# A change to a kernel

A Trainium2 kernel in Tile. Each change is traced through the code before it is run; then its result is given, and at the end why.

## The inputs

From the reference program:

~~~python
D_MODEL = 2048
BATCH = 1
SEQ = 512
DEPTH = 1
CHUNK = 64
D_MIX = D_MODEL
D_A = D_MIX // 2
D_B = D_MIX - D_A
GROUP_DIM = 64
N_GROUPS_A = D_A // GROUP_DIM
N_GROUPS_B = D_B // GROUP_DIM
CONV_A_WIDTH = 3
CONV_B_WIDTH = 31
D_IN = 3 * D_A + 2 * D_B
D_FF = 4 * D_MODEL
EPS = 1e-6
kernel_name = "hybrid_shortconv_conformer_conv_block"
_drawn_inputs = setup_inputs
def setup_inputs(seed: int = 0) -> dict:
    key = jax.random.key(seed)
    ks = jax.random.split(key, 16)
    f32 = jnp.float32
    def normal(k, shape, scale):
        return jax.random.normal(k, shape, f32) * scale
    def gain(k, n):
        return jnp.ones((DEPTH, n), f32) + normal(k, (DEPTH, n), 0.02)
    return {
        "x": normal(ks[0], (BATCH, SEQ, D_MODEL), 1.0),
        "mix_pre_gain": gain(ks[1], D_MODEL),
        "w_in": normal(ks[2], (DEPTH, D_MODEL, D_IN), D_MODEL ** -0.5),
        "conv_a_w": normal(ks[3], (DEPTH, CONV_A_WIDTH, D_A), CONV_A_WIDTH ** -0.5),
        "conv_b_w": normal(ks[4], (DEPTH, CONV_B_WIDTH, D_B), CONV_B_WIDTH ** -0.5),
        "conv_b_bias": normal(ks[5], (DEPTH, D_B), 0.02),
        "ln_b_gain": gain(ks[6], D_B),
        "ln_b_bias": normal(ks[7], (DEPTH, D_B), 0.02),
        "w_out": normal(ks[8], (DEPTH, D_MIX, D_MODEL), D_MIX ** -0.5),
        "mix_post_gain": gain(ks[9], D_MODEL),
        "mlp_pre_gain": gain(ks[10], D_MODEL),
        "w_up": normal(ks[11], (DEPTH, D_MODEL, D_FF), D_MODEL ** -0.5),
        "w_down": normal(ks[12], (DEPTH, D_FF, D_MODEL), D_FF ** -0.5),
        "mlp_post_gain": gain(ks[13], D_MODEL),
    }
def setup_inputs(seed=0):
    import zlib
    import numpy as np
    out = dict(_drawn_inputs(seed))
    spreads = {}
    factors = {'conv_b_bias': 3.24,
     'ln_b_gain': 5.826,
     'ln_b_bias': 7.285,
     'mix_post_gain': 3.732,
     'mlp_pre_gain': 13.362,
     'mlp_post_gain': 17.156}
    for name, (base, spread) in spreads.items():
        noise = np.random.default_rng([zlib.crc32(name.encode()), seed]).standard_normal(out[name].shape)
        drawn = base * np.exp(spread * noise) if base else spread * noise
        out[name] = __import__('jax').numpy.asarray(drawn.astype(out[name].dtype))
    for name, factor in factors.items():
        out[name] = (out[name] * factor).astype(out[name].dtype)
    return out
~~~

## The kernel

This version passes the check below.

~~~python
from collections import deque
from contextlib import ExitStack
import concourse.bass as bass
import concourse.tile as tile
from concourse import mybir
from concourse._compat import with_exitstack
F32 = mybir.dt.float32
F32R = mybir.dt.float32r
AF = mybir.ActivationFunctionType
ALU = mybir.AluOpType
P = 128
S = 512
TOK = S // 2
D = 2048
DA = 1024
FF = 8192
EPS = 1e-6
KT = D // P
HALF = KT // 2
WCOLS = HALF * P
TAPS_A = 3
TAPS_B = 31
NB = DA // P
N_UP = FF // P
CHUNK = HALF
N_CHUNK = N_UP // CHUNK
START = 4
UP_PLAIN = 8
MT_B, MT_C, MT_V, MT_VAL, MT_GATE = (i * NB for i in range(5))
_PAR = {}
_at = 0
for _name, _n in (
    ("mix_pre_gain", KT),
    ("conv_a_w", TAPS_A * NB),
    ("conv_b_w", TAPS_B * NB),
    ("conv_b_bias", NB),
    ("ln_b_gain", NB),
    ("ln_b_bias", NB),
    ("mix_post_gain", KT),
    ("mlp_pre_gain", KT),
    ("mlp_post_gain", KT),
):
    _PAR[_name] = _at
    _at += _n
N_PAR = _at
@with_exitstack
def encoder_block(ctx: ExitStack, tc: tile.TileContext, x, par, w_in, w_out, w_up, w_down, out):
    nc = tc.nc
    pool = lambda name, bufs, **kw: ctx.enter_context(tc.tile_pool(name=name, bufs=bufs, **kw))
    const = pool("const", 1)
    stats = pool("stats", 2)
    tmp = pool("tmp", 9)
    raws = pool("raws", 6)
    slots = pool("slots", 42)
    psum = pool("psum", 7, space=bass.MemoryType.PSUM)
    psum_stat = pool("psum_stat", 1, space=bass.MemoryType.PSUM)
    dram = pool("dram", 1, space=bass.MemoryType.DRAM)
    ctx.enter_context(tc.manual_schedule())
    serial = iter(range(1 << 20))
    new = lambda p, shape, dt, tag: p.tile(shape, dt, name=f"{tag}_{next(serial)}", tag=tag)
    scratch = lambda cols=S: new(tmp, [P, cols], F32, "tmp")
    slot = lambda shape, dt=F32: new(slots, shape, dt, "slot")
    bank = lambda cols=S: new(psum, [P, cols], F32, "bank")
    par_sb = const.tile([P, N_PAR], F32, name="par_sb")
    nc.scalar.dma_start(par_sb, par)
    col = lambda name, i: par_sb[:, _PAR[name] + i : _PAR[name] + i + 1]
    ones = const.tile([P, P], F32, name="ones")
    nc.gpsimd.memset(ones, 1.0)
    eps = const.tile([P, 1], F32, name="eps")
    nc.gpsimd.memset(eps, EPS)
    def split(value, hi, lo, gain=None):
        if gain is None:
            nc.scalar.activation(hi, value, AF.Copy)
            nc.vector.tensor_tensor(lo, value, hi.bitcast(F32), op=ALU.subtract)
        else:
            nc.scalar.activation(hi, value, AF.Copy, scale=gain)
            nc.vector.scalar_tensor_tensor(
                out=lo, in0=value, scalar=gain, in1=hi.bitcast(F32), op0=ALU.mult, op1=ALU.subtract
            )
    def split_pair(value, gain=None):
        t = slot([P, 2, S], F32R)
        split(value, t[:, 0, :], t[:, 1, :], gain)
        return t
    class Stationary:
        AHEAD = 6
        def __init__(self):
            self.sources, self.raw, self.jobs, self.high, self.parts = [], [], [], [], []
            self.taken = 0
        def source(self, ap):
            self.sources.append(ap)
            return len(self.sources) - 1
        def load(self, upto):
            while len(self.raw) < min(upto, len(self.sources)):
                t = new(raws, [P, WCOLS], F32, "raw")
                nc.sync.dma_start(t, self.sources[len(self.raw)])
                self.raw.append(t)
        def get(self, n):
            self.load(n + 1)
            return self.raw[n]
        def plain(self, ap):
            n = self.source(ap)
            self.jobs.append((lambda: self.get(n), n + 1))
        def strassen(self, l11, l12, l21, l22):
            n11, n21, n22, n12 = (self.source(a) for a in (l11, l21, l22, l12))
            s = {}
            def add(name, a, b, op=ALU.subtract):
                s[name] = slot([P, WCOLS])
                nc.vector.tensor_tensor(s[name], a, b, op=op)
            def p1():
                return self.get(n11)
            def p6():
                add("s1", self.get(n21), self.get(n22), ALU.add)
                add("s2", s["s1"], self.get(n11))
                return s["s2"]
            def p5():
                return s["s1"]
            def p2():
                return self.get(n12)
            def p7():
                add("s3", self.get(n11), self.get(n21))
                return s["s3"]
            def p4():
                add("s4", self.get(n12), s["s2"])
                return self.get(n22)
            def p3():
                return s["s4"]
            first = n11
            self.jobs += [
                (p1, 0), (p6, 0), (p5, 0), (p2, 0), (p7, first + 2), (p4, first + 4), (p3, first + 4)
            ]
        def prepare(self, upto):
            upto = min(upto, len(self.jobs))
            while len(self.parts) < upto:
                while len(self.high) < min(len(self.parts) + 2, len(self.jobs)):
                    value = self.jobs[len(self.high)][0]()
                    hi = slot([P, WCOLS], F32R)
                    nc.scalar.activation(hi, value, AF.Copy)
                    self.high.append((value, hi))
                value, hi = self.high[len(self.parts)]
                lo = slot([P, WCOLS], F32R)
                nc.vector.tensor_tensor(lo, value, hi.bitcast(F32), op=ALU.subtract)
                done = self.jobs[len(self.parts)][1]
                if done:
                    self.load(done + self.AHEAD)
                self.parts.append((hi, lo))
        def take(self, n, ahead):
            first = self.taken
            self.taken += n
            self.prepare(self.taken + ahead)
            got = self.parts[first : first + n]
            self.parts[first : first + n] = [None] * n
            return got
    W = Stationary()
    halves = lambda w: [w[:, h * WCOLS : (h + 1) * WCOLS] for h in range(2)]
    def plain_tiles(w, order, group=0):
        for h in range(2):
            for m in order[:group]:
                W.plain(halves(w[m])[h])
        for m in order[group:]:
            for h in halves(w[m]):
                W.plain(h)
    short = deque((j, m + j) for j in range(NB) for m in (MT_C, MT_V, MT_B))
    in_plan = []
    for j in range(NB):
        in_plan += [("b", j, MT_GATE + j), ("b", j, MT_VAL + j)]
        if j > 0:
            in_plan += [("a", *short.popleft()) for _ in range(2)]
    in_plan += [("a", *s) for s in short]
    plain_tiles(w_in, [m for _, _, m in in_plan], START)
    plain_tiles(w_out, list(range(KT)), START)
    plain_tiles(w_up, list(range(UP_PLAIN)), START)
    for m in range(UP_PLAIN, N_UP, 2):
        W.strassen(*halves(w_up[m]), *halves(w_up[m + 1]))
    for c in range(N_CHUNK - 1):
        for m in range(KT):
            W.plain(w_down[c, m])
    for _ in range(2):
        for m in range(KT):
            W.plain(w_down[N_CHUNK - 1, m])
    def products(ps, blocks, first=True, last=True):
        todo = []
        for (shi, slo), (mhi, mlo) in blocks:
            todo += [(shi, mlo), (slo, mhi)]
        todo += [(shi, mhi) for (shi, _), (mhi, _) in blocks]
        for n, (s, m) in enumerate(todo):
            nc.tensor.matmul(ps, s, m, start=first and n == 0, stop=last and n == len(todo) - 1)
    def block(part, b):
        return tuple(w[:, b * P : (b + 1) * P] for w in part)
    def both(pair, cols=slice(0, S)):
        return pair[:, 0, cols], pair[:, 1, cols]
    def full_tile(parts, moving):
        ps = bank()
        products(ps, [(block(parts[k // HALF], k % HALF), both(moving[k])) for k in range(KT)])
        return ps
    def k_major(n, make_moving):
        pss = [bank() for _ in range(n)]
        for k in range(KT):
            h, b = divmod(k, HALF)
            if b == 0:
                parts = W.take(n, 0)
            mhi, mlo = both(make_moving(k))
            for ps, part in zip(pss, parts):
                hi, lo = block(part, b)
                nc.tensor.matmul(ps, hi, mlo, start=k == 0, stop=False)
                nc.tensor.matmul(ps, lo, mhi, start=False, stop=False)
                nc.tensor.matmul(ps, hi, mhi, start=False, stop=k == KT - 1)
        return pss
    def column_sums(tiles, cols=S):
        ps = new(psum_stat, [P, S], F32, "sums")
        for n, t in enumerate(tiles):
            nc.tensor.matmul(ps[:, :cols], ones, t, start=n == 0, stop=n == len(tiles) - 1)
        return ps[:, :cols]
    def inverse_root(ps, count, cols=S):
        y, v = scratch(cols), scratch(cols)
        nc.scalar.activation(y, ps, AF.Abs_reciprocal_sqrt, scale=1.0 / count, bias=eps)
        nc.vector.tensor_scalar(
            out=v, in0=ps, scalar1=1.0 / count, scalar2=EPS, op0=ALU.mult, op1=ALU.add
        )
        nc.vector.scalar_tensor_tensor(out=v, in0=v, scalar=-0.5, in1=y, op0=ALU.mult, op1=ALU.mult)
        nc.vector.tensor_tensor(v, v, y, op=ALU.mult)
        r = new(stats, [P, cols], F32, "rstd")
        nc.vector.scalar_tensor_tensor(out=r, in0=v, scalar=1.5, in1=y, op0=ALU.add, op1=ALU.mult)
        return r
    class Sum:
        def __init__(self, cols=S):
            self.total, self.cols = None, cols
        def add(self, t):
            if self.total is None:
                self.total = new(stats, [P, self.cols], F32, "sum")
                nc.gpsimd.tensor_copy(self.total, t)
            else:
                nc.gpsimd.tensor_tensor(self.total, self.total, t, op=ALU.add)
        def square(self, t):
            sq = scratch(self.cols)
            nc.scalar.activation(sq, t, AF.Square)
            return sq
        def add_square(self, t):
            self.add(self.square(t))
    background = deque()
    def pump(n):
        done = 0
        while background and done < n:
            alone, f = background[0]
            if alone and done:
                break
            background.popleft()
            f()
            done += 1
            if alone:
                break
    xs = {}
    def load_x(upto):
        for k in range(len(xs), min(upto, KT)):
            xs[k] = scratch()
            nc.sync.dma_start(xs[k], x[:, k * S : (k + 1) * S])
    x_sum = Sum()
    def mixer_input(k):
        load_x(k + 4)
        t = split_pair(xs[k], col("mix_pre_gain", k))
        x_sum.add_square(xs[k])
        u.append(t)
        return t
    load_x(1)
    W.load(2)
    load_x(2)
    u = []
    pss = k_major(START, mixer_input)
    half_par = const.tile([P, (TAPS_B + 2) * NB], F32, name="half_par")
    half = {}
    for name, at, n in (
        ("conv_b_w", 0, TAPS_B * NB), ("ln_b_gain", TAPS_B * NB, NB), ("ln_b_bias", (TAPS_B + 1) * NB, NB)
    ):
        nc.vector.tensor_scalar(
            out=half_par[:, at : at + n], in0=par_sb[:, _PAR[name] : _PAR[name] + n],
            scalar1=0.5, scalar2=None, op0=ALU.mult,
        )
        half[name] = at
    half_col = lambda name, i: half_par[:, half[name] + i : half[name] + i + 1]
    conv_b, conv_sum = [], Sum()
    norm = {}
    def glu(j, ps_gate, ps_val):
        g = slot([P, TAPS_B - 1 + S])
        nc.gpsimd.memset(g[:, : TAPS_B - 1], 0.0)
        t, v = scratch(), scratch()
        nc.vector.tensor_tensor(t, ps_gate, norm["x"], op=ALU.mult)
        nc.scalar.activation(t, t, AF.Tanh, scale=0.5)
        nc.vector.tensor_tensor(v, ps_val, norm["x"], op=ALU.mult)
        nc.vector.scalar_tensor_tensor(
            out=g[:, TAPS_B - 1 :], in0=t, scalar=1.0, in1=v, op0=ALU.add, op1=ALU.mult
        )
        if j % 2 == 0:
            norm["conv"] = slot([P, 2, S])
        acc = norm["conv"][:, j % 2, :]
        conv_b.append(acc)
        def tap(k):
            w = half_col("conv_b_w", k * NB + j)
            if k == 0:
                nc.vector.tensor_scalar(
                    out=acc, in0=g[:, :S], scalar1=w, scalar2=col("conv_b_bias", j),
                    op0=ALU.mult, op1=ALU.add,
                )
            else:
                nc.vector.scalar_tensor_tensor(
                    out=acc, in0=g[:, k : k + S], scalar=w, in1=acc, op0=ALU.mult, op1=ALU.add
                )
        for k in range(TAPS_B):
            background.append((False, lambda k=k: tap(k)))
        background.append((False, lambda: conv_sum.add(acc)))
    mixed = [None] * KT
    def short_conv(j, ps_c, ps_v, ps_b):
        r = norm["x"]
        c, v = scratch(), scratch()
        nc.vector.tensor_tensor(c, ps_c, r, op=ALU.mult)
        nc.vector.tensor_tensor(v, ps_v, r, op=ALU.mult)
        cv = slot([P, TAPS_A - 1 + S])
        nc.gpsimd.memset(cv[:, : TAPS_A - 1], 0.0)
        nc.vector.tensor_tensor(cv[:, TAPS_A - 1 :], c, v, op=ALU.mult)
        t = scratch()
        w = lambda k: col("conv_a_w", k * NB + j)
        nc.vector.tensor_scalar(out=t, in0=cv[:, :S], scalar1=w(0), scalar2=None, op0=ALU.mult)
        for k in range(1, TAPS_A):
            nc.vector.scalar_tensor_tensor(
                out=t, in0=cv[:, k : k + S], scalar=w(k), in1=t, op0=ALU.mult, op1=ALU.add
            )
        b = scratch()
        nc.vector.tensor_tensor(b, ps_b, r, op=ALU.mult)
        nc.vector.tensor_tensor(b, b, t, op=ALU.mult)
        mixed[j] = split_pair(b)
    ln_sum = Sum()
    def ln_mean():
        norm["mean"] = column_sums([conv_sum.total])
    def ln_center(j):
        t = conv_b[j]
        nc.vector.scalar_tensor_tensor(
            out=t, in0=norm["mean"], scalar=-1.0 / DA, in1=t, op0=ALU.mult, op1=ALU.add
        )
        ln_sum.add_square(t)
    def ln_var():
        norm["var"] = column_sums([ln_sum.total])
    def ln_root():
        norm["ln"] = inverse_root(norm["var"], DA)
    def ln_scale(j):
        t = conv_b[j]
        nc.vector.tensor_tensor(t, t, norm["ln"], op=ALU.mult)
        nc.scalar.activation(
            t, t, AF.Identity, scale=half_col("ln_b_gain", j), bias=half_col("ln_b_bias", j)
        )
        th = scratch()
        nc.scalar.activation(th, t, AF.Tanh)
        nc.vector.scalar_tensor_tensor(out=t, in0=th, scalar=1.0, in1=t, op0=ALU.add, op1=ALU.mult)
        mixed[NB + j] = split_pair(t)
    def layer_norm():
        background.append((True, ln_mean))
        for j in range(NB):
            background.append((False, lambda j=j: ln_center(j)))
        background.append((True, ln_var))
        background.append((False, ln_root))
        for j in range(NB):
            background.append((False, lambda j=j: ln_scale(j)))
    def x_norm():
        norm["x"] = inverse_root(column_sums([x_sum.total]), D)
    held = {"a": [], "b": []}
    evacuate = [x_norm] + [
        lambda j=j: glu(j, pss[2 * j], pss[2 * j + 1]) for j in range(START // 2)
    ]
    for n, (kind, j, m) in enumerate(in_plan[START:]):
        parts = W.take(2, 2)
        if n > 0:
            for f in evacuate:
                f()
            evacuate = []
        ps = full_tile(parts, u)
        if n == 0:
            for f in evacuate:
                f()
            evacuate = []
        held[kind].append(ps)
        if len(held[kind]) == (2 if kind == "b" else 3):
            evacuate.append(
                lambda f=glu if kind == "b" else short_conv, j=j, a=held[kind]: f(j, *a)
            )
            held[kind] = []
            if kind == "b" and j == NB - 1:
                evacuate.append(layer_norm)
        pump(9)
    last_short = evacuate
    o, o_sum = [None] * KT, Sum()
    def keep_output(m, ps):
        if m % 2 == 0:
            norm["o"] = slot([P, 2, S])
        o[m] = norm["o"][:, m % 2, :]
        nc.scalar.activation(o[m], ps, AF.Copy)
        sq = o_sum.square(ps)
        if m < KT - 1:
            o_sum.add(sq)
        return sq
    def mixed_input(k):
        if k == 0:
            for f in last_short:
                f()
        while mixed[k] is None:
            pump(1)
        if k < NB:
            pump(3)
        return mixed[k]
    pss = k_major(START, mixed_input)
    evacuate = [lambda m=m, ps=ps: keep_output(m, ps) for m, ps in enumerate(pss)]
    for m in range(START, KT):
        parts = W.take(2, 2)
        for f in evacuate:
            f()
        ps = full_tile(parts, mixed)
        evacuate = [lambda m=m, ps=ps: keep_output(m, ps)]
    last_sq = evacuate[0]()
    xr = []
    for k in range(0, KT, 2):
        t = slot([P, 2, S])
        nc.sync.dma_start(t, x[:, k * S : (k + 2) * S].rearrange("p (a b) -> p a b", a=2))
        xr.append(t)
    rstd_o = inverse_root(column_sums([o_sum.total, last_sq]), D)
    h_dram = dram.tile([P, KT * S], F32, name="h_dram")
    h_sum = Sum()
    lower, upper = slice(0, TOK), slice(TOK, S)
    mlp_in = []
    def mlp_input(k):
        h, t = xr[k // 2][:, k % 2, :], o[k]
        nc.vector.tensor_tensor(t, t, rstd_o, op=ALU.mult)
        nc.vector.scalar_tensor_tensor(
            out=h, in0=t, scalar=col("mix_post_gain", k), in1=h, op0=ALU.mult, op1=ALU.add
        )
        nc.scalar.activation(o[k], h, AF.Copy, scale=col("mlp_pre_gain", k))
        mlp_in.append(split_pair(o[k]))
        nc.scalar.dma_start(h_dram[:, k * S : (k + 1) * S], h)
        h_sum.add_square(h)
        return mlp_in[k]
    z_dram = dram.tile([P, N_UP * S], F32, name="z_dram")
    def relu_squared(m, value, out):
        nc.scalar.activation(out, value, AF.Relu)
        nc.scalar.activation(out, out, AF.Square)
        nc.scalar.dma_start(z_dram[:, m * S : (m + 1) * S], out)
    def h_norm():
        r = inverse_root(column_sums([h_sum.total]), D)
        nc.vector.tensor_tensor(r, r, r, op=ALU.mult)
        norm["h squared"] = r
    add = lambda out, a, b, op=ALU.add: nc.vector.tensor_tensor(out, a, b, op=op)
    t12, t3, t4 = [], [], []
    def right_sums(i):
        even, odd = o[2 * i], o[2 * i + 1]
        if i % 2 == 0:
            t3.append(slot([P, 4, TOK], F32R))
        if i % 4 == 0:
            t4.append(slot([P, 4, TOK]))
        s12, s3 = scratch(), scratch(TOK)
        add(s12[:, lower], even[:, upper], even[:, lower], ALU.subtract)
        add(s12[:, upper], odd[:, upper], s12[:, lower], ALU.subtract)
        add(s3, odd[:, upper], even[:, upper], ALU.subtract)
        add(t4[i // 4][:, i % 4, :], s12[:, upper], odd[:, lower], ALU.subtract)
        t12.append(split_pair(s12))
        split(s3, t3[i // 2][:, i % 2 * 2, :], t3[i // 2][:, i % 2 * 2 + 1, :])
    def last_right_sum(i):
        split(t4[i // 4][:, i % 4, :], *both(mlp_in[2 * i], upper))
    right_factor = {
        "r11": lambda i: both(mlp_in[2 * i], lower),
        "r21": lambda i: both(mlp_in[2 * i + 1], lower),
        "r22": lambda i: both(mlp_in[2 * i + 1], upper),
        "t1": lambda i: both(t12[i], lower),
        "t2": lambda i: both(t12[i], upper),
        "t3": lambda i: (t3[i // 2][:, i % 2 * 2, :], t3[i // 2][:, i % 2 * 2 + 1, :]),
        "t4": lambda i: both(mlp_in[2 * i], upper),
    }
    pending = deque()
    def run_pending():
        while pending:
            pending.popleft()()
    pss = k_major(START, mlp_input)
    late = [h_norm] + [lambda m=m, ps=ps: relu_squared(m, ps, scratch()) for m, ps in enumerate(pss)]
    for m in range(START, UP_PLAIN):
        parts = W.take(2, 2)
        run_pending()
        ps = full_tile(parts, mlp_in)
        pending.extend(late)
        late = []
        pending.append(lambda m=m, ps=ps: relu_squared(m, ps, scratch()))
        n = HALF // (UP_PLAIN - START)
        for i in range((m - START) * n, (m - START + 1) * n):
            right_sums(i)
    late_sums = deque(range(HALF))
    def product(name):
        (part,) = W.take(1, 3)
        run_pending()
        for _ in range(2):
            if late_sums:
                last_right_sum(late_sums.popleft())
        ps = bank(TOK)
        products(ps, [(block(part, i), right_factor[name](i)) for i in range(HALF)])
        return ps
    def evacuate(f, *args):
        pending.append(lambda: f(*args))
    for m in range(UP_PLAIN, N_UP, 2):
        c1, c2 = scratch(), scratch()
        p1, u = scratch(TOK), scratch(TOK)
        evacuate(nc.scalar.activation, p1, product("r11"), AF.Copy)
        evacuate(add, u, p1, product("t2"))
        p5 = product("t1")
        evacuate(add, c1[:, upper], u, p5)
        evacuate(add, c1[:, lower], p1, product("r21"))
        evacuate(add, u, u, product("t3"))
        evacuate(add, c2[:, upper], u, p5)
        evacuate(add, c2[:, lower], u, product("t4"), ALU.subtract)
        evacuate(relu_squared, m + 1, c2, c2)
        evacuate(add, c1[:, upper], c1[:, upper], product("r22"))
        evacuate(relu_squared, m, c1, c1)
    acc = []
    z, z_raw = {}, {}
    def load_z(k):
        z_raw[k] = scratch()
        nc.sync.dma_start(z_raw[k], z_dram[:, k * S : (k + 1) * S])
    def scale_z(k):
        add(z_raw[k], z_raw[k], norm["h squared"], ALU.mult)
    def split_z(k):
        z[k] = split_pair(z_raw.pop(k))
    def accumulate(c, m, ps, cols):
        if c == 0:
            if m % 2 == 0:
                norm["acc"] = slot([P, 2, S])
            acc.append(norm["acc"][:, m % 2, :])
            nc.scalar.activation(acc[m], ps, AF.Copy)
        else:
            add(acc[m][:, cols], acc[m][:, cols], ps)
    def down_tile(c, m, cols=slice(0, S)):
        (part,) = W.take(1, 3)
        run_pending()
        ps = bank(cols.stop - cols.start)
        products(ps, [(block(part, i), both(z[c * CHUNK + i], cols)) for i in range(CHUNK)])
        pending.append(lambda: accumulate(c, m, ps, cols))
    for k in range(2):
        load_z(k)
    for k in range(CHUNK):
        if k + 2 < CHUNK:
            load_z(k + 2)
        scale_z(k)
        split_z(k)
    for c in range(N_CHUNK - 1):
        for m in range(KT):
            down_tile(c, m)
            k = (c + 1) * CHUNK + m // 2
            if m % 2 == 0:
                load_z(k)
                if m > 0:
                    split_z(k - 1)
            else:
                scale_z(k)
        split_z((c + 2) * CHUNK - 1)
    h_back = {}
    def finish(cols, z_sum, last_sq):
        r = inverse_root(column_sums([z_sum.total, last_sq], TOK), D, TOK)
        for m in range(KT):
            def one(m=m):
                t, h = acc[m][:, cols], h_back[m]
                add(t, t, r, ALU.mult)
                nc.vector.scalar_tensor_tensor(
                    out=h[:, cols], in0=t, scalar=col("mlp_post_gain", m), in1=h[:, cols],
                    op0=ALU.mult, op1=ALU.add,
                )
                nc.sync.dma_start(out[:, m * S + cols.start : m * S + cols.stop], h[:, cols])
            yield one
    todo = deque()
    for n, cols in enumerate((lower, upper)):
        z_sum = Sum(TOK)
        for m in range(KT):
            down_tile(N_CHUNK - 1, m, cols)
            if n == 0:
                if m % 2 == 0:
                    pair = slot([P, 2, S])
                    nc.sync.dma_start(
                        pair, h_dram[:, m * S : (m + 2) * S].rearrange("p (a b) -> p a b", a=2)
                    )
                h_back[m] = pair[:, m % 2, :]
            if m < KT - 1:
                pending.append(lambda m=m, s=z_sum, cols=cols: s.add_square(acc[m][:, cols]))
            if todo and m > 0:
                pending.append(todo.popleft())
        run_pending()
        sq = z_sum.square(acc[KT - 1][:, cols])
        steps = finish(cols, z_sum, sq)
        todo.extend(steps)
        if n == 1:
            while todo:
                todo.popleft()()
def _blocks(w, k_order):
    k, m = w.shape
    w = w.reshape(k // P, P, m // P, P)[k_order]
    return w.transpose(2, 1, 0, 3).reshape(m // P, P, len(k_order) * P)
def _channels(v):
    return v.reshape(-1, P).T
def kernel(**inputs):
    import numpy as np
    import concourse.bacc as bacc
    from concourse.bass_utils import run_bass_kernel_spmd
    a = {k: np.asarray(v) for k, v in inputs.items()}
    natural = list(range(KT))
    even_odd = natural[0::2] + natural[1::2]
    w_up, w_down = a["w_up"][0], a["w_down"][0]
    arrays = {
        "x_in": a["x"][0].T.reshape(KT, P, S).transpose(1, 0, 2).reshape(P, KT * S),
        "par_in": np.concatenate([_channels(a[name][0]) for name in _PAR], axis=1),
        "w_in_in": _blocks(a["w_in"][0], natural),
        "w_out_in": _blocks(a["w_out"][0], natural),
        "w_up_in": np.concatenate(
            [
                _blocks(w_up[:, : UP_PLAIN * P], natural),
                _blocks(w_up[:, UP_PLAIN * P :], even_odd),
            ]
        ),
        "w_down_in": np.stack(
            [
                _blocks(w_down, list(range(c * CHUNK, (c + 1) * CHUNK)))
                for c in range(N_CHUNK)
            ]
        ),
    }
    arrays = {k: np.ascontiguousarray(v) for k, v in arrays.items()}
    nc = bacc.Bacc("TRN2", target_bir_lowering=False, num_devices=1, dynamic_dma_scratch_size=1024)
    args = [nc.dram_tensor(k, v.shape, F32, kind="ExternalInput").ap() for k, v in arrays.items()]
    args.append(nc.dram_tensor("h_out", (P, KT * S), F32, kind="ExternalOutput").ap())
    with tile.TileContext(nc) as tc:
        encoder_block(tc, *args)
    r = run_bass_kernel_spmd(nc, [arrays], core_ids=[0])
    got = r.results[0]["h_out"]
    return got.reshape(P, KT, S).transpose(2, 1, 0).reshape(1, S, D)
~~~

## The check

Each version is built for the chip and then run in the instruction-level simulator with its race detector on. The run must end, and the outputs must be finite and agree with the reference within bounds. A version can fail by a data race, a semaphore race, a deadlock, NaN or inf, wrong values, a read of memory that it has not written, or a refusal by the build. The simulator fills memory that was never written with NaN and refuses most reads of bytes that still belong to an earlier tile. Tile gives a tile its slot at its first write; tiles of one tag take their slots in the order in which the code first writes them, while other ready work may be reordered; a deadlock over slots is found when the kernel is built.

## Change 1, to the kernel above

~~~diff
--- before.py
+++ after.py
@@ -62,7 +62,7 @@
     slot = lambda shape, dt=F32: new(slots, shape, dt, "slot")
     bank = lambda cols=S: new(psum, [P, cols], F32, "bank")
     par_sb = const.tile([P, N_PAR], F32, name="par_sb")
-    nc.scalar.dma_start(par_sb, par)
+    nc.scalar.dma_start(par_sb[:, :KT], par[:, :KT])
     col = lambda name, i: par_sb[:, _PAR[name] + i : _PAR[name] + i + 1]
     ones = const.tile([P, P], F32, name="ones")
     nc.gpsimd.memset(ones, 1.0)
@@ -97,6 +97,22 @@
         def get(self, n):
             self.load(n + 1)
             return self.raw[n]
+        def pieces(self, count):
+            assert not self.raw and not self.parts
+            for n in range(count):
+                self.raw.append(new(raws, [P, WCOLS], F32, "raw"))
+                self.high.append(None)
+                self.parts.append((slot([P, WCOLS], F32R), slot([P, WCOLS], F32R)))
+            raw, parts = list(self.raw), list(self.parts)
+            def load(i):
+                c = slice(i * 2 * P, (i + 1) * 2 * P)
+                for n in range(count):
+                    nc.sync.dma_start(raw[n][:, c], self.sources[n][:, c])
+            def cut(i):
+                c = slice(i * 2 * P, (i + 1) * 2 * P)
+                for n in range(count):
+                    split(raw[n][:, c], *(t[:, c] for t in parts[n]))
+            return load, cut
         def plain(self, ap):
             n = self.source(ap)
             self.jobs.append((lambda: self.get(n), n + 1))
@@ -159,13 +175,8 @@
         for m in order[group:]:
             for h in halves(w[m]):
                 W.plain(h)
-    short = deque((j, m + j) for j in range(NB) for m in (MT_C, MT_V, MT_B))
-    in_plan = []
-    for j in range(NB):
-        in_plan += [("b", j, MT_GATE + j), ("b", j, MT_VAL + j)]
-        if j > 0:
-            in_plan += [("a", *short.popleft()) for _ in range(2)]
-    in_plan += [("a", *s) for s in short]
+    in_plan = [("b", j, m + j) for j in range(NB) for m in (MT_GATE, MT_VAL)]
+    in_plan += [("a", j, m + j) for j in range(NB) for m in (MT_C, MT_V, MT_B)]
     plain_tiles(w_in, [m for _, _, m in in_plan], START)
     plain_tiles(w_out, list(range(KT)), START)
     plain_tiles(w_up, list(range(UP_PLAIN)), START)
@@ -198,6 +209,8 @@
             h, b = divmod(k, HALF)
             if b == 0:
                 parts = W.take(n, 0)
+            if HALF // 2 <= b and b - HALF // 2 < n:
+                W.prepare(W.taken + b - HALF // 2 + 1)
             mhi, mlo = both(make_moving(k))
             for ps, part in zip(pss, parts):
                 hi, lo = block(part, b)
@@ -236,35 +249,46 @@
             return sq
         def add_square(self, t):
             self.add(self.square(t))
-    background = deque()
+    chains = [deque() for _ in range(3)]
+    norm_steps = deque()
     def pump(n):
-        done = 0
-        while background and done < n:
-            alone, f = background[0]
-            if alone and done:
-                break
-            background.popleft()
-            f()
-            done += 1
-            if alone:
-                break
+        while n > 0:
+            ready = [c for c in chains if c]
+            for c in ready:
+                c.popleft()()
+            n -= len(ready)
+            if not any(chains[:2]) and norm_steps and not norm_steps[0][0]:
+                norm_steps.popleft()[1]()
+                n -= 3
+            elif not ready:
+                return
+    def pump_sums():
+        if not any(chains[:2]) and norm_steps and norm_steps[0][0]:
+            norm_steps.popleft()[1]()
     xs = {}
     def load_x(upto):
         for k in range(len(xs), min(upto, KT)):
             xs[k] = scratch()
             nc.sync.dma_start(xs[k], x[:, k * S : (k + 1) * S])
     x_sum = Sum()
+    load_pieces, cut_pieces = W.pieces(START)
     def mixer_input(k):
-        load_x(k + 4)
+        if k % 2 == 0 and k < HALF:
+            cut_pieces(k // 2)
         t = split_pair(xs[k], col("mix_pre_gain", k))
         x_sum.add_square(xs[k])
         u.append(t)
         return t
-    load_x(1)
-    W.load(2)
-    load_x(2)
+    for i in range(HALF // 2):
+        load_x(2 * i + 1)
+        load_pieces(i)
+        load_x(2 * i + 2)
+    nc.scalar.dma_start(par_sb[:, KT:], par[:, KT:])
+    W.load(START + 2)
+    load_x(KT)
     u = []
     pss = k_major(START, mixer_input)
+    x_sums = column_sums([x_sum.total])
     half_par = const.tile([P, (TAPS_B + 2) * NB], F32, name="half_par")
     half = {}
     for name, at, n in (
@@ -303,29 +327,32 @@
                 nc.vector.scalar_tensor_tensor(
                     out=acc, in0=g[:, k : k + S], scalar=w, in1=acc, op0=ALU.mult, op1=ALU.add
                 )
-        for k in range(TAPS_B):
-            background.append((False, lambda k=k: tap(k)))
-        background.append((False, lambda: conv_sum.add(acc)))
+        chains[j % 2].extend((lambda k=k: tap(k)) for k in range(TAPS_B))
+        chains[j % 2].append(lambda: conv_sum.add(acc))
     mixed = [None] * KT
     def short_conv(j, ps_c, ps_v, ps_b):
         r = norm["x"]
-        c, v = scratch(), scratch()
-        nc.vector.tensor_tensor(c, ps_c, r, op=ALU.mult)
-        nc.vector.tensor_tensor(v, ps_v, r, op=ALU.mult)
+        c, v, b, t = (scratch() for _ in range(4))
         cv = slot([P, TAPS_A - 1 + S])
         nc.gpsimd.memset(cv[:, : TAPS_A - 1], 0.0)
-        nc.vector.tensor_tensor(cv[:, TAPS_A - 1 :], c, v, op=ALU.mult)
-        t = scratch()
-        w = lambda k: col("conv_a_w", k * NB + j)
-        nc.vector.tensor_scalar(out=t, in0=cv[:, :S], scalar1=w(0), scalar2=None, op0=ALU.mult)
-        for k in range(1, TAPS_A):
-            nc.vector.scalar_tensor_tensor(
-                out=t, in0=cv[:, k : k + S], scalar=w(k), in1=t, op0=ALU.mult, op1=ALU.add
-            )
-        b = scratch()
-        nc.vector.tensor_tensor(b, ps_b, r, op=ALU.mult)
-        nc.vector.tensor_tensor(b, b, t, op=ALU.mult)
-        mixed[j] = split_pair(b)
+        for to, ps in ((c, ps_c), (v, ps_v), (b, ps_b)):
+            nc.vector.tensor_tensor(to, ps, r, op=ALU.mult)
+        def tap(k):
+            w = col("conv_a_w", k * NB + j)
+            if k == 0:
+                nc.vector.tensor_scalar(
+                    out=t, in0=cv[:, :S], scalar1=w, scalar2=None, op0=ALU.mult
+                )
+            else:
+                nc.vector.scalar_tensor_tensor(
+                    out=t, in0=cv[:, k : k + S], scalar=w, in1=t, op0=ALU.mult, op1=ALU.add
+                )
+        def finish():
+            mixed[j] = split_pair(b)
+        chains[2].append(lambda: nc.vector.tensor_tensor(cv[:, TAPS_A - 1 :], c, v, op=ALU.mult))
+        chains[2].extend((lambda k=k: tap(k)) for k in range(TAPS_A))
+        chains[2].append(lambda: nc.vector.tensor_tensor(b, b, t, op=ALU.mult))
+        chains[2].append(finish)
     ln_sum = Sum()
     def ln_mean():
         norm["mean"] = column_sums([conv_sum.total])
@@ -350,30 +377,24 @@
         nc.vector.scalar_tensor_tensor(out=t, in0=th, scalar=1.0, in1=t, op0=ALU.add, op1=ALU.mult)
         mixed[NB + j] = split_pair(t)
     def layer_norm():
-        background.append((True, ln_mean))
-        for j in range(NB):
-            background.append((False, lambda j=j: ln_center(j)))
-        background.append((True, ln_var))
-        background.append((False, ln_root))
-        for j in range(NB):
-            background.append((False, lambda j=j: ln_scale(j)))
+        norm_steps.append((True, ln_mean))
+        norm_steps.extend((False, lambda j=j: ln_center(j)) for j in range(NB))
+        norm_steps.append((True, ln_var))
+        norm_steps.append((False, ln_root))
+        norm_steps.extend((False, lambda j=j: ln_scale(j)) for j in range(NB))
     def x_norm():
-        norm["x"] = inverse_root(column_sums([x_sum.total]), D)
+        norm["x"] = inverse_root(x_sums, D)
     held = {"a": [], "b": []}
     evacuate = [x_norm] + [
         lambda j=j: glu(j, pss[2 * j], pss[2 * j + 1]) for j in range(START // 2)
     ]
-    for n, (kind, j, m) in enumerate(in_plan[START:]):
+    for kind, j, m in in_plan[START:]:
         parts = W.take(2, 2)
-        if n > 0:
-            for f in evacuate:
-                f()
-            evacuate = []
+        for f in evacuate:
+            f()
+        evacuate = []
+        pump_sums()
         ps = full_tile(parts, u)
-        if n == 0:
-            for f in evacuate:
-                f()
-            evacuate = []
         held[kind].append(ps)
         if len(held[kind]) == (2 if kind == "b" else 3):
             evacuate.append(
@@ -382,7 +403,7 @@
             held[kind] = []
             if kind == "b" and j == NB - 1:
                 evacuate.append(layer_norm)
-        pump(9)
+        pump(10)
     last_short = evacuate
     o, o_sum = [None] * KT, Sum()
     def keep_output(m, ps):
@@ -400,8 +421,6 @@
                 f()
         while mixed[k] is None:
             pump(1)
-        if k < NB:
-            pump(3)
         return mixed[k]
     pss = k_major(START, mixed_input)
     evacuate = [lambda m=m, ps=ps: keep_output(m, ps) for m, ps in enumerate(pss)]
~~~

### Trace

1. The diff, hunk by hunk.
 - `par_sb` is loaded by two DMAs on the scalar queue: columns `[:KT]` first and `[KT:]` later.
 - `Stationary.pieces` makes 4 "raw" tiles and 8 "slot" tiles, filled in quarters of 256 columns.
 - `in_plan` becomes all "b" tiles, then all "a" tiles.
 - `k_major` calls `W.prepare` at b = 4..7.
 - `background` becomes three `chains` plus `norm_steps`, with `pump` and `pump_sums`.
 - `mixer_input` no longer calls `load_x(k + 4)`. It cuts pieces at k = 0, 2, 4, 6.
 - A load prologue is added: x and pieces, then `par_sb[:, KT:]`, `W.load(START + 2)` and `load_x(KT)`, tag "tmp".
 - `x_sums` is taken early from "sums".
 - `glu`, `short_conv` and `layer_norm` queue work differently. The first-trip evacuation order changes, `pump(9)` becomes `pump(10)`, and `pump(3)` goes.

2. Parameters. Is any `par_sb` column read before it is written? `_PAR["mix_pre_gain"]` is 0 and spans KT = 16 columns, which are the only ones `mixer_input` uses. The first later column is read by `half_par`, written in the code after the second DMA. Column slices of source and destination both match, so this closes.

3. Pieces. `load_pieces(i)` for i = 0..3 writes columns 0..255, 256..511, 512..767 and 768..1023 of each raw tile, which is all of WCOLS = 1024. Do the matmuls read uncut columns? `block(part, b)` reads b*128..b*128+127. At k = 0 quarter 0 is cut, which covers b = 0, 1. At k = 6 quarter 3 is cut, which covers b = 6, 7. At k = 8, b = 0 again, and `W.take(4, 0)` asks for parts 4..7, which `prepare` has made at b = 4..7. The first `take` finds `len(self.parts)` = 4 and does nothing. Data coverage is right.

4. The "raw" tag has 6 buffers. `pieces` fills 4, and `W.load(6)` loads sources 4 and 5, giving 6 in all. None of these six loads waits for a release.

5. The "tmp" tag has 9 buffers (`tmp = pool("tmp", 9)`). The prologue by hand:
 - i = 0: `load_x(1)` writes xs[0], `load_x(2)` writes xs[1].
 - i = 1: xs[2], xs[3].
 - i = 3: xs[6], xs[7]. Eight tiles are held.
 - `load_x(KT)`: `range(8, 16)` calls `scratch()` eight times. xs[8] takes the ninth and last buffer. xs[9] needs a release.

6. What releases xs[0]? Its accessors are the load, the two instructions of `split_pair(xs[0], ...)`, and the square in `x_sum.add_square(xs[0])`. That last one runs `sq = scratch(self.cols)` and then `nc.scalar.activation(sq, t, AF.Square)`. `sq` is also tag "tmp", so the last reader of xs[0] is itself the first write of another "tmp" tile.

7. Can that `sq` have a buffer? It is first written after xs[9]..xs[15] in code order, since `load_x(KT)` stands before `k_major(START, mixer_input)`. Within one tag first writes follow code order, so `sq` for k = 0 is the 17th request. xs[9], the 10th, waits for one of xs[0]..xs[8] to be released. Each of those has its own `add_square` whose output is a still later "tmp" tile. The cycle is: load of xs[9] waits for release of some xs[i], i ≤ 8; that waits for the square of xs[i]; that waits for its `sq` buffer; that waits for xs[9].

8. Could another "tmp" tile free a buffer? Before `k_major`, the only `scratch()` calls are in `load_x`. `split_pair` takes "slot" tiles and `Sum.total` is in `stats`, so nothing else holds or returns a "tmp" buffer. Even if `sq` were allowed to pass xs[9], all nine buffers would be held by xs[0]..xs[8], none releasable without a square, so the cycle stays. The earlier version wrote xs[0]..xs[3], then the square at k = 0, then xs[4], so squares interleaved with loads and at most a few x tiles were outstanding. The removed `load_x(k + 4)` was the throttle. This is a fault on every schedule.

9. Remaining places: raw tiles in `k_major`. At k = 4, `prepare(5)` ends with `self.load(5 + 6)`, loading sources 6..10. At k = 5, `prepare(6)` extends `high` to 7 entries and reads raw 6 before the last cut (k = 6) has released raw 0. Raw 6 can only take the buffer of raw 4, freed after its hi and lo. Whether a non-oldest buffer may be chosen depends on the allocator; taking a free slot from a pool would allow it. This stays open, and is later than step 7 in any case.

10. PSUM. `bank` has 7 buffers. The first `full_tile` bank after START = 4 is requested after x_norm, glu(0) and glu(1), which read the four earlier banks. `x_sums` holds the one "sums" bank until `inverse_root(x_sums, D)`, emitted before the next `column_sums`. No cycle is seen here.

11. `pump` against `mixed_input`. Could Python loop for ever with `ln_mean` or `ln_var` at the head, since `pump` skips steps flagged True? Conv steps total 8 × 32 = 256. By loop trip 11, 120 are done. glu(7) arrives at trip 12, leaving 136. Trips 12..14 remove 30, and each following group of three removes 8 + 8 + 10 = 26, so the chains empty near trip 27 of 36. `pump_sums` then issues `ln_mean` about trip 28, the eight centers take about two trips, and `ln_var` follows by about trip 31. The remaining steps are flagged False, so `mixed_input` can finish. The suspicion closes.

12. The conv taps still run in order within a chain, and j and j+1 use separate halves of `norm["conv"]`. The `short_conv` steps stay in order in `chains[2]`. `mixed[0]` is available through `pump` after `last_short`. Values look unchanged.

13. Weighing. The "tmp" cycle of steps 5 to 8 is certain and is met in the first phase of the kernel, when slots are assigned during the build. The raw-buffer question of step 9 would only give the same kind of failure later. The forecast is a deadlock over "tmp" slots: 16 x tiles requested against 9 buffers, with the squares that would release them queued behind the loads.

Verdict before the run: it deadlocks (chance of passing: 4 in 100).

### Result

The version deadlocked.

~~~text
DeadlockException: Deadlock detected!
Tile tmp_23_137 (needed by I-138, InstDMACopy from kernel.py::272) is waiting for a slot of tag 'tmp' of pool 'tmp' (bufs=9); all of that tag's slots are held by tmp_12_98, tmp_13_104, tmp_14_106, tmp_15_112, tmp_16_114, tmp_17_120, tmp_18_122, tmp_19_128, tmp_22_135.
If the tiles on a line above must be live at the same time, raise bufs= for their tag or give some of them another tag.
  line 645, in kernel: with tile.TileContext(nc) as tc:
~~~

## Trying a fix

Steps 5 to 8 found it: tmp_23_137 is xs[9], and tmp_12 to tmp_19 plus tmp_22 are xs[0] to xs[8], filling bufs=9. The loads need their throttle again. Step 9's raw tiles need one too, since raw 0 to 3 stay held until the last cut.

~~~diff
--- before.py
+++ after.py
@@ -87,4 +87,5 @@
             self.sources, self.raw, self.jobs, self.high, self.parts = [], [], [], [], []
             self.taken = 0
+            self.uncut = 0
         def source(self, ap):
             self.sources.append(ap)
@@ -105,4 +106,5 @@
                 self.parts.append((slot([P, WCOLS], F32R), slot([P, WCOLS], F32R)))
             raw, parts = list(self.raw), list(self.parts)
+            self.uncut = count
             def load(i):
                 c = slice(i * 2 * P, (i + 1) * 2 * P)
@@ -113,4 +115,6 @@
                 for n in range(count):
                     split(raw[n][:, c], *(t[:, c] for t in parts[n]))
+                if c.stop == WCOLS:
+                    self.uncut = 0
             return load, cut
         def plain(self, ap):
@@ -158,5 +162,5 @@
                 done = self.jobs[len(self.parts)][1]
                 if done:
-                    self.load(done + self.AHEAD)
+                    self.load(done + self.AHEAD - self.uncut)
                 self.parts.append((hi, lo))
         def take(self, n, ahead):
@@ -274,4 +278,5 @@
     load_pieces, cut_pieces = W.pieces(START)
     def mixer_input(k):
+        load_x(k + HALF)
         if k % 2 == 0 and k < HALF:
             cut_pieces(k // 2)
@@ -286,5 +291,4 @@
     nc.scalar.dma_start(par_sb[:, KT:], par[:, KT:])
     W.load(START + 2)
-    load_x(KT)
     u = []
     pss = k_major(START, mixer_input)
~~~

In code order at most eight x tiles and one square are live, which fits 9. Raw tiles stay at six: at k = 4, 5, 6 one is freed and one loaded, and after the last cut the full lead returns. The risk is a second count: in the third k_major, at k = 15, slots reach 8 + 1 + 16 + 16 + 1 = 42, exactly the pool. No excess is seen, so a pass is likely. Chance of passing: 84 in 100.

The patched version passed the check.

The run confirms that the patched version builds and passes; it was not run on a chip. `load_x(k + HALF)` cures the "tmp" cycle. It gives up loading xs[8] to xs[15] ahead of the loop; the pieces and chains stay. The `self.uncut` hunk never ran alone, so its need is unproven. It shortens the raw lookahead by four tiles until the last cut. No other place in the code clearly needs mending.

## Why change 1 failed

The deciding rule, stated with the check, is that tiles of one tag are first written in code order. A load that waits for a buffer therefore cannot be freed by an instruction whose own output is a later tile of that tag.

Before the change `load_x(k + 4)` stood in `mixer_input`, so the square of step k was written after no more than four x tiles that still awaited their squares, and nine buffers left room for it.

On a chip. The build stops while the instructions are being ordered, so no program exists and nothing reaches a chip.

The trace in hindsight. Steps 5 to 8 decided it and hold; the message names that tag. The doubt of step 9, raw tiles loaded `5 + 6` ahead inside `k_major`, is not settled. The message names only "tmp", and the patched version lowers that lookahead until the last cut, so the full lead with four raw tiles still uncut was not run with the "tmp" cycle gone. Steps 3 and 10 to 12 cover lines that the patched version keeps, and it passes.

To carry over. When prefetch loads move ahead of the loop that consumes them, count the tiles of their tag requested before the first release against `bufs`, and check whether the last reader itself writes a new tile of that same tag.
